# Expert token gather given a second buffer: the gather of the next item lands beside the live tile and a GpSimd copy moves it in

A Trainium2 kernel in raw Bass, reviewed for correctness before it was run.

## The reference

~~~python
import jax, jax.numpy as jnp
from jax import lax
import numpy as np
D_MODEL = 1024
BATCH = 1
SEQ = 1024
DEPTH = 1
DEC_BATCH = 1
DEC_SEQ = 32
PAST_LEN = 128
CHUNK = 64
PLE_DIM = 256
MIX_WIDTH = D_MODEL
CONV_CH = MIX_WIDTH // 2
POOL_CH = MIX_WIDTH - CONV_CH
CONV_K = 31
POOL_WINDOWS = (2, 4, 8, 16)
N_POOL_GROUPS = len(POOL_WINDOWS)
POOL_GROUP = POOL_CH // N_POOL_GROUPS
POOL_HIST = max(POOL_WINDOWS) - 1
IN_COLS = 2 * CONV_CH + POOL_CH
N_EXPERT_GROUPS = 4
EXPERTS_PER_GROUP = 8
N_EXPERTS = N_EXPERT_GROUPS * EXPERTS_PER_GROUP
TOP_K = 2
D_EXPERT = D_MODEL // 2
DISPATCH_BLOCK = 128
EPS = 1e-6
kernel_name = "hybrid_conv_pool_hmoe_stream_step"
def rmsnorm(x, g):
    xf = x.astype(jnp.float32)
    y = xf * lax.rsqrt(jnp.mean(xf * xf, axis=-1, keepdims=True) + EPS)
    return (y * g.astype(jnp.float32)).astype(x.dtype)
def layernorm(x, g, b):
    xf = x.astype(jnp.float32)
    mu = jnp.mean(xf, axis=-1, keepdims=True)
    xc = xf - mu
    y = xc * lax.rsqrt(jnp.mean(xc * xc, axis=-1, keepdims=True) + EPS)
    return (y * g.astype(jnp.float32) + b.astype(jnp.float32)).astype(x.dtype)
def causal_dwconv(a_ext, w, b):
    y = lax.conv_general_dilated(
        a_ext, w.astype(a_ext.dtype)[:, None, :], window_strides=(1,), padding='VALID',
        dimension_numbers=('NWC', 'WIO', 'NWC'), feature_group_count=a_ext.shape[-1])
    return y + b.astype(a_ext.dtype)
def multiscale_pool(u_ext, pos0, w_lin, scale):
    n, L, C = u_ext.shape
    T = L - POOL_HIST
    uf = u_ext.astype(jnp.float32)
    cs = jnp.concatenate([jnp.zeros((n, 1, C), jnp.float32), jnp.cumsum(uf, axis=1)], axis=1)
    pos = pos0 + jnp.arange(T)
    outs = []
    for g, w in enumerate(POOL_WINDOWS):
        sl = slice(g * POOL_GROUP, (g + 1) * POOL_GROUP)
        wsum = cs[:, POOL_HIST + 1:POOL_HIST + 1 + T, sl] - cs[:, POOL_HIST + 1 - w:POOL_HIST + 1 - w + T, sl]
        cnt = jnp.minimum(w, pos + 1).astype(jnp.float32)[None, :, None]
        outs.append(wsum / cnt - uf[:, POOL_HIST:, sl])
    pooled = jnp.stack(outs, axis=2)
    mixed = jnp.einsum('ntgc,gcd->ntgd', pooled, w_lin.astype(jnp.float32)).reshape(n, T, C)
    return (mixed * scale.astype(jnp.float32)).astype(u_ext.dtype)
def hier_moe(h, w_rg, b_rg, w_re, b_re, w_gate, w_up, w_down):
    T, D = h.shape
    hf = h.astype(jnp.float32)
    g_logits = hf @ w_rg.astype(jnp.float32) + b_rg.astype(jnp.float32)
    g_prob = jax.nn.softmax(g_logits, axis=-1)
    g_sel = jnp.argmax(g_logits, axis=-1)
    g_w = jnp.take_along_axis(g_prob, g_sel[:, None], axis=1)
    e_logits = (hf @ w_re.astype(jnp.float32) + b_re.astype(jnp.float32)).reshape(T, N_EXPERT_GROUPS, EXPERTS_PER_GROUP)
    e_logits = jnp.take_along_axis(e_logits, g_sel[:, None, None], axis=1)[:, 0]
    e_val, e_idx = lax.top_k(e_logits, TOP_K)
    gate = (jax.nn.softmax(e_val, axis=-1) * g_w).reshape(-1)
    eid = (g_sel[:, None] * EXPERTS_PER_GROUP + e_idx).reshape(-1)
    tok = jnp.broadcast_to(jnp.arange(T)[:, None], (T, TOP_K)).reshape(-1)
    A = T * TOP_K
    order = jnp.argsort(eid)
    eid_s, tok_s, gate_s = eid[order], tok[order], gate[order]
    counts = jnp.zeros((N_EXPERTS,), jnp.int32).at[eid].add(1)
    start = jnp.cumsum(counts) - counts
    padded = (counts + DISPATCH_BLOCK - 1) // DISPATCH_BLOCK * DISPATCH_BLOCK
    pend = jnp.cumsum(padded)
    pstart = pend - padded
    slot = pstart[eid_s] + jnp.arange(A) - start[eid_s]
    n_blocks = (A + N_EXPERTS * (DISPATCH_BLOCK - 1) + DISPATCH_BLOCK - 1) // DISPATCH_BLOCK
    slot_tok = jnp.zeros((n_blocks * DISPATCH_BLOCK,), jnp.int32).at[slot].set(tok_s)
    blk_e = jnp.minimum(jnp.searchsorted(pend, jnp.arange(n_blocks) * DISPATCH_BLOCK, side='right'), N_EXPERTS - 1)
    xb = h[slot_tok].reshape(n_blocks, DISPATCH_BLOCK, D)
    def expert_block(args):
        xe, e = args
        hid = jax.nn.silu(xe @ w_gate[e]) * (xe @ w_up[e])
        return hid @ w_down[e]
    yb = lax.map(expert_block, (xb, blk_e)).reshape(-1, D)
    contrib = yb[slot] * gate_s[:, None].astype(h.dtype)
    return jnp.zeros_like(h).at[tok_s].add(contrib)
def trunk(x, p, conv_hist, pool_hist, pos0, params):
    (g_mix, w_in, w_dw, b_dw, g_conv_ln, b_conv_ln, w_pw, b_pw, w_pool, pool_scale, w_out,
     g_ffn, w_route_group, b_route_group, w_route_expert, b_route_expert,
     w_exp_gate, w_exp_up, w_exp_down, g_ple, w_ple_gate, b_ple_gate, w_ple_proj, g_final) = params
    n, T, D = x.shape
    conv_new, pool_new = [], []
    for i in range(DEPTH):
        h = rmsnorm(x, g_mix[i])
        z = h @ w_in[i]
        a = z[..., :CONV_CH] * jax.nn.sigmoid(z[..., CONV_CH:2 * CONV_CH])
        u = z[..., 2 * CONV_CH:]
        a_ext = jnp.concatenate([conv_hist[i].astype(a.dtype), a], axis=1)
        u_ext = jnp.concatenate([pool_hist[i].astype(u.dtype), u], axis=1)
        conv_new.append(a_ext[:, -(CONV_K - 1):])
        pool_new.append(u_ext[:, -POOL_HIST:])
        c = jax.nn.silu(layernorm(causal_dwconv(a_ext, w_dw[i], b_dw[i]), g_conv_ln[i], b_conv_ln[i]))
        o_a = c @ w_pw[i] + b_pw[i]
        o_b = multiscale_pool(u_ext, pos0, w_pool[i], pool_scale[i])
        x = x + jnp.concatenate([o_a, o_b], axis=-1) @ w_out[i]
        h2 = rmsnorm(x, g_ffn[i])
        x = x + hier_moe(h2.reshape(n * T, D), w_route_group[i], b_route_group[i], w_route_expert[i],
                         b_route_expert[i], w_exp_gate[i], w_exp_up[i], w_exp_down[i]).reshape(n, T, D)
        gate = jax.nn.sigmoid(rmsnorm(x, g_ple[i]) @ w_ple_gate[i] + b_ple_gate[i])
        x = x + gate * (p[i].astype(x.dtype) @ w_ple_proj[i])
    return rmsnorm(x, g_final), jnp.stack(conv_new), jnp.stack(pool_new)
def setup_inputs(seed: int = 0) -> dict:
    key = jax.random.key(seed)
    ks = iter(jax.random.split(key, 40))
    f32 = jnp.float32
    def nrm(shape, scale):
        return jax.random.normal(next(ks), shape, f32) * scale
    def gain(shape):
        return 1.0 + 0.01 * jax.random.normal(next(ks), shape, f32)
    return {
        "x_prompt": nrm((BATCH, SEQ, D_MODEL), 1.0),
        "x_sample": nrm((DEC_BATCH, DEC_SEQ, D_MODEL), 1.0),
        "state_conv": nrm((DEPTH, DEC_BATCH, CONV_K - 1, CONV_CH), 0.5),
        "state_pool": nrm((DEPTH, DEC_BATCH, POOL_HIST, POOL_CH), 0.5),
        "p_prompt": nrm((DEPTH, BATCH, SEQ, PLE_DIM), 1.0),
        "p_sample": nrm((DEPTH, DEC_BATCH, DEC_SEQ, PLE_DIM), 1.0),
        "g_mix": gain((DEPTH, D_MODEL)),
        "w_in": nrm((DEPTH, D_MODEL, IN_COLS), D_MODEL ** -0.5),
        "w_dw": nrm((DEPTH, CONV_K, CONV_CH), CONV_K ** -0.5),
        "b_dw": nrm((DEPTH, CONV_CH), 0.02),
        "g_conv_ln": gain((DEPTH, CONV_CH)),
        "b_conv_ln": nrm((DEPTH, CONV_CH), 0.02),
        "w_pw": nrm((DEPTH, CONV_CH, CONV_CH), CONV_CH ** -0.5),
        "b_pw": nrm((DEPTH, CONV_CH), 0.02),
        "w_pool": nrm((DEPTH, N_POOL_GROUPS, POOL_GROUP, POOL_GROUP), POOL_GROUP ** -0.5),
        "pool_scale": 1.0 + 0.1 * jax.random.normal(next(ks), (DEPTH, POOL_CH), f32),
        "w_out": nrm((DEPTH, MIX_WIDTH, D_MODEL), MIX_WIDTH ** -0.5),
        "g_ffn": gain((DEPTH, D_MODEL)),
        "w_route_group": nrm((DEPTH, D_MODEL, N_EXPERT_GROUPS), D_MODEL ** -0.5),
        "b_route_group": nrm((DEPTH, N_EXPERT_GROUPS), 0.01),
        "w_route_expert": nrm((DEPTH, D_MODEL, N_EXPERTS), D_MODEL ** -0.5),
        "b_route_expert": nrm((DEPTH, N_EXPERTS), 0.01),
        "w_exp_gate": nrm((DEPTH, N_EXPERTS, D_MODEL, D_EXPERT), D_MODEL ** -0.5),
        "w_exp_up": nrm((DEPTH, N_EXPERTS, D_MODEL, D_EXPERT), D_MODEL ** -0.5),
        "w_exp_down": nrm((DEPTH, N_EXPERTS, D_EXPERT, D_MODEL), D_EXPERT ** -0.5),
        "g_ple": gain((DEPTH, D_MODEL)),
        "w_ple_gate": nrm((DEPTH, D_MODEL, D_MODEL), D_MODEL ** -0.5),
        "b_ple_gate": nrm((DEPTH, D_MODEL), 0.02),
        "w_ple_proj": nrm((DEPTH, PLE_DIM, D_MODEL), PLE_DIM ** -0.5),
        "g_final": gain((D_MODEL,)),
    }
def reference(x_prompt, x_sample, state_conv, state_pool, p_prompt, p_sample,
              g_mix, w_in, w_dw, b_dw, g_conv_ln, b_conv_ln, w_pw, b_pw, w_pool, pool_scale, w_out,
              g_ffn, w_route_group, b_route_group, w_route_expert, b_route_expert,
              w_exp_gate, w_exp_up, w_exp_down, g_ple, w_ple_gate, b_ple_gate, w_ple_proj, g_final):
    assert x_sample.shape[1] <= CHUNK
    params = (g_mix, w_in, w_dw, b_dw, g_conv_ln, b_conv_ln, w_pw, b_pw, w_pool, pool_scale, w_out,
              g_ffn, w_route_group, b_route_group, w_route_expert, b_route_expert,
              w_exp_gate, w_exp_up, w_exp_down, g_ple, w_ple_gate, b_ple_gate, w_ple_proj, g_final)
    nb = x_prompt.shape[0]
    zero_conv = jnp.zeros((DEPTH, nb, CONV_K - 1, CONV_CH), x_prompt.dtype)
    zero_pool = jnp.zeros((DEPTH, nb, POOL_HIST, POOL_CH), x_prompt.dtype)
    y_prompt, conv_p, pool_p = trunk(x_prompt, p_prompt, zero_conv, zero_pool, 0, params)
    y_sample, conv_s, pool_s = trunk(x_sample, p_sample, state_conv, state_pool, PAST_LEN, params)
    return (y_prompt, y_sample, conv_p, pool_p, conv_s, pool_s)
_drawn_inputs = setup_inputs
def setup_inputs(seed=0):
    import zlib
    import numpy as np
    out = dict(_drawn_inputs(seed))
    spreads = {}
    factors = {'g_mix': 18.466,
     'g_conv_ln': 32.461,
     'b_conv_ln': 18.303,
     'b_route_group': 19.754,
     'b_route_expert': 50.24,
     'g_ple': 200.0,
     'b_ple_gate': 200.0,
     'g_final': 200.0,
     'state_pool': 14.784,
     'b_dw': 5.055,
     'b_pw': 8.0,
     'g_ffn': 8.0,
     'p_prompt': 3.3,
     'p_sample': 3.255,
     'w_ple_gate': 4.699,
     'w_ple_proj': 3.289}
    for name, (base, spread) in spreads.items():
        noise = np.random.default_rng([zlib.crc32(name.encode()), seed]).standard_normal(out[name].shape)
        drawn = base * np.exp(spread * noise) if base else spread * noise
        out[name] = __import__('jax').numpy.asarray(drawn.astype(out[name].dtype))
    for name, factor in factors.items():
        out[name] = (out[name] * factor).astype(out[name].dtype)
    return out
~~~

## The kernel before

This version passed the check below.

Parts that the change does not touch are left out, as marked.

~~~python
from contextlib import ExitStack
import concourse.bass as bass
from concourse import mybir
F32, F32R = mybir.dt.float32, mybir.dt.float32r
BF16, I32 = mybir.dt.bfloat16, mybir.dt.int32
ACT, ALU, AX = mybir.ActivationFunctionType, mybir.AluOpType, mybir.AxisListType
P = 128
D, SEQ, DEC, CH = 1024, 1024, 32, 512
PLE, TAPS, POOL_HIST, POOL_GROUPS = 256, 31, 15, 4
CONV_HIST = TAPS - 1
GROUPS, PER_GROUP, D_EXP = 4, 8, 512
EXPERTS = GROUPS * PER_GROUP
EPS = 1e-6
KD = D // P
KE = D_EXP // P
KC = CH // P
GAP = 32
SAMPLE = SEQ + GAP
TILES = (SAMPLE + DEC + P - 1) // P
ROWS = TILES * P
COLS = SAMPLE + DEC
CHUNKS = 3
CHUNK_AT = (0, 384, 640, COLS)
assert GAP >= CONV_HIST
P_BDW, P_GLN, P_BLN, P_BPW, P_SCALE = TAPS, TAPS + 1, TAPS + 2, TAPS + 3, TAPS + 4
P_CHIST = TAPS + 5
P_PHIST = P_CHIST + CONV_HIST
P_ALL = P_PHIST + POOL_HIST
BLOCK, SIDES = 64, P // 64
QUAD = 32
QUARTERS, TURNS = P // QUAD, BLOCK // QUAD
MAX_BLOCKS = (SEQ + DEC + BLOCK - 1) // BLOCK
MAX_EXTRA = 2 * (SEQ + DEC) // BLOCK
ITEMS = EXPERTS + MAX_EXTRA
PIECE = 2048
SLOTS = 3
FIXED = 3
assert FIXED == QUARTERS - 1
LINE = 8
LINES = -(-ITEMS // LINE)
FIRST = 1 << 22
NEAREST = 1.5 * BLOCK * 2 ** 23
LATE = 4
# ... lines 44 to 47 left out
GU, DOWN = (0, 1, 2, 3), (4, 5)
PIECES = GU + DOWN
LANDED = (16,) * len(PIECES)
USED_AT = (0, 0, 1, 1, 2, 3)
# ... lines 52 to 54 left out
        src = S.w_experts[m][0, e, :, :].rearrange("o (p h c) n -> p (o h) (c n)", p=P, h=2)[:, h, :]
    else:
        first = 2 * P * (s - DOWN[0])
        src = S.w_experts[2][0, e, first:first + 2 * P, :].rearrange("o (p k) n -> p (o k n)", p=P)
    eng.dma_start(dst, src).then_inc(loaded, 16)
def load_piece(eng, S, s, n, slot, e):
    if type(n) is not int or n >= 2:
        eng.wait_ge(S.raw_loaded[s], (n - 1) * LANDED[s])
    if type(n) is not int:
        eng.sem_inc(S.waits_met, 1)
    if type(n) is not int or n >= 3:
        eng.wait_ge(S.w_ready[s], n - 1)
    if type(n) is not int:
        eng.sem_inc(S.waits_met, 1)
    piece_from(eng, S, s, S.raw[:, slot, s, :], e, S.raw_loaded[s])
def copy_piece(eng, S, n, s, items):
    eng.wait_ge(S.raw_loaded[s], n * LANDED[s])
    eng.wait_ge(S.w_used[USED_AT[s]], items)
    raw = S.raw[:, bass.ds((n + 1) % 2, 1), s, :]
    copy = eng.copy if s in (0, 2, 4) else eng.tensor_copy
    copy(S.work[s][:, :], raw).then_inc(S.w_ready[s], 1)
def gather_tokens(pool, S, i):
    if type(i) is int and i == 0:
        ids = [S.item_tokens[:, g, 0:1] for g in range(TURNS)]
    else:
        pool.tensor_copy(S.ids[:, :], S.item_tokens[:, :, bass.ds(i, 1)].rearrange("p g o -> p (g o)")).then_inc(S.ids_ready, 1)
        pool.wait_ge(S.ids_ready, i)
        pool.sem_inc(S.waits_met, 1)
        ids = [S.ids[:, g:g + 1] for g in range(TURNS)]
    for g in range(TURNS):
        pool.indirect_dma_start(out=S.x_tokens[:, g, :], out_offset=None,
                                in_=S.h2_rows.rearrange("t (q n) -> (t q) n", q=QUARTERS),
                                in_offset=bass.IndirectOffsetOnAxis(ap=ids[g], axis=0)).then_inc(S.x_gathered, 16)
def gate_lo(dve, S, s):
    dve.tensor_tensor(S.ple_lo[s][:, :], S.raw[:, 1, s, :], S.ple_hi[s][:, :].bitcast(F32), ALU.subtract).then_inc(S.ple_split, 1)
def gather_y(pool, S, t):
    for k, (dst, got) in enumerate(((S.room[0:2], S.y1_in), (S.room[2:4], S.y2_in))):
        pool.indirect_dma_start(out=dst[t % 2], out_offset=None, in_=S.y_rows[:, :],
                                in_offset=bass.IndirectOffsetOnAxis(ap=S.out_row[:, k, t:t + 1], axis=0)).then_inc(got[t % 2], 16)
def late_project(pe, S, t, ps, halves=(0, 1)):
    pe.wait_ge(S.proj_w_loaded, 32)
    for h in halves:
        for k in range(PLE // P):
            half = slice(h * 512, (h + 1) * 512)
            last = pe.matmul(ps[:, half], S.p_late[:, t - LATE, k, :], S.late_w[:, k, half], start=(k == 0), stop=(k == PLE // P - 1))
    if halves[-1] == 1:
        last.then_inc(S.late_projected, 1)
def late_leave(act, S, t, ps):
    act.wait_ge(S.late_projected, t - LATE + 1)
    act.activation(S.late_rows[t - LATE], ps, ACT.Copy).then_inc(S.late_left, 1)
class Shared:
    pass
PARTS = ("g", "a", "u")
PART_AT = {"a": 0, "g": CH, "u": 2 * CH}
KH = KD // 2
HALF = D // 2
BATCHES = tuple((t,) for t in range(TILES))
DEEP = 6
GROUP_TILES = ((0,), (1, 2), (3, 4), (5, 6), (7, 8))
GROUPS_A = 3
PARTED = len(GROUP_TILES)
SPLIT = 5 * P
BLOCKS = 2 * KC
BLOCK_ORDER = (0, 1, 2, 4, 5, 6, 7, 3)
POOL_TAPS = (12,) * KC + (14,) * KC
VEC_TAPS = tuple(TAPS - n for n in POOL_TAPS)
TAPS_BEFORE = tuple(sum(POOL_TAPS[:v]) for v in range(2 * KC))
ADDS_BEFORE = tuple(sum(POOL_TAPS[:v]) - v for v in range(2 * KC))
STEPS_BEFORE = tuple(sum(VEC_TAPS[:v]) - v for v in range(2 * KC))
# ... lines 124 to 129 left out
def front(nc, S, i):
    A_PAD, U_PAD = CONV_HIST, POOL_HIST
# ... lines 132 to 138 left out
    with ExitStack() as ctx:
        sb = lambda n, s, d=F32, at=ctx: at.enter_context(nc.sbuf_tensor(n, s, d))
        sem = lambda n: S.stack.enter_context(nc.semaphore(n))
# ... lines 142 to 153 left out
        with ExitStack() as first:
# ... lines 155 to 163 left out
            inv, count = sb("window_by_count", [P, POOL_GROUPS, 16], F32, first), sb("count", [P, 16], F32, first)
            rows = sb("param_rows", [P_ALL, CH], F32, first)
            tail = sb("state_tail", [P, KC, 90], F32, first)
        wo_hi = sb("w_out_hi", [P, KD, D], F32R)
# ... lines 168 to 188 left out
        bank = [ctx.enter_context(nc.psum_tensor(f"bank{b}", [P, 512], F32)) for b in range(5)]
        taps_bank = ctx.enter_context(nc.psum_tensor("taps_bank", [P, 1024], F32))
# ... lines 191 to 220 left out
        with nc.Block(no_gpsimd_drain=True) as block:
            @block.sync
            def _(sp):
# ... lines 224 to 246 left out
                for at, part in ((0, i["w_dw"][0]), (P_BDW, i["b_dw"]), (P_GLN, i["g_conv_ln"]), (P_BLN, i["b_conv_ln"]),
                                 (P_BPW, i["b_pw"]), (P_SCALE, i["pool_scale"]), (P_CHIST, i["state_conv"][0, 0]),
                                 (P_PHIST, i["state_pool"][0, 0])):
                    sp.dma_start(rows[at:at + part.shape[0], :], part).then_inc(par_loaded, 16)
                load_w(0, "u")
                for t in range(DEEP, TILES):
# ... lines 253 to 414 left out
            def _(act):
# ... lines 416 to 443 left out
                def us(c, n):
                    q = c * CHUNKS + n
                    if c > 0 and n == 0:
                        act.wait_ge(pool_done, c)
                    act.wait_ge(z_ready["u"], q + 1)
# ... lines 449 to 496 left out
                def o_to_hi(m, first, last):
                    if m == 1 and first == 0:
                        act.wait_ge(wo_split, 2)
                    if m >= 2 and first == 0:
# ... lines 501 to 745 left out
            def _(dve):
# ... lines 747 to 827 left out
                def variance(m):
                    dve.wait_ge(var_sum, m + 1)
                    for j, t in enumerate(GROUP_TILES[m]):
                        n = rows_of[t]
                        dve.tensor_scalar(ln_var[0:n, t:t + 1], var_bank[0:n, j:j + 1], EPS, None, ALU.add).then_inc(var_ready, 1)
                def diagonals(m):
                    dve.wait_ge(ln_ready, GROUP_TILES[m][-1] + 1)
# ... lines 835 to 875 left out
                for g in range(POOL_GROUPS):
                    dve.tensor_scalar(inv[:, g, :], count[:, :], float(2 << g), None, ALU.min).then_inc(inv_step, 1)
                dve.wait_ge(inv_step, 1 + POOL_GROUPS)
                dve.reciprocal(inv[:, :, :], inv[:, :, :]).then_inc(inv_step, 1)
                dve.wait_ge(inv_step, 2 + POOL_GROUPS)
                for g in range(POOL_GROUPS):
                    dve.tensor_scalar(inv[:, g, :], inv[:, g, :], float(2 << g), None, ALU.mult).then_inc(inv_step, 1)
                dve.wait_ge(inv_step, 2 + 2 * POOL_GROUPS)
                mean(0)
# ... lines 885 to 1364 left out
def tables(sb):
    T, E = TILES, EXPERTS
# ... lines 1367 to 1378 left out
def routing_tables(pool, S):
# ... lines 1380 to 1385 left out
    iota(t.own_lane[:, :], [[0, 1]], 0, BLOCK)
    iota(t.own_ids[:, :], [[0, 1]], 0, QUARTERS)
    iota(t.spread[:, 0:2], [[1, 2]], 0, 0)
    iota(t.spread[:, 2:].rearrange("p (a b) -> p a b", b=6), [[1, 5], [5, 6]], 2, 0)
    iota(t.tie_row[:, :], [[-1, E]], 0, 0)
    iota(t.tie_col[:, :], [[0, 1]], 0, -1)
    iota(t.tile_ids.rearrange("p (k t) j -> p k t j", k=2), [[0, 2], [QUARTERS * P, T], [0, LINE]], 0, 0)
    iota(t.expert_row[:, :], [[0, P]], 0, 1)
    pool.memset(t.valid[:, :, :], 1.0)
    pool.memset(t.valid_by_block[:, :, :], float(BLOCK))
    pool.memset(t.own_quarter[:, :], float(QUARTERS - 1))
    pool.memset(t.first_row[:, :, 0:T - 1], 0.0)
    iota(t.first_row[:, :, T - 1], [[0, 2]], 0, 1)
# ... lines 1399 to 1402 left out
    for e in range(FIXED):
        pool.memset(t.tie_row[:, e:e + 1], float(FIRST >> e))
        quarter = QUARTERS - 1 - e
        pool.affine_select(out=t.own_quarter[:, :], in_=t.own_quarter[:, :], compare_op=ALU.is_ge, fill=float(quarter - 1),
                           base=-quarter * QUAD, pattern=[[0, 1]], channel_multiplier=1)
# ... lines 1408 to 1410 left out
    pool.affine_select(out=t.tri[:, :], in_=t.tri[:, :], compare_op=ALU.is_gt, fill=0.0,
                       base=0, pattern=[[1, P]], channel_multiplier=-1)
    for rows in (t.valid, t.valid_by_block):
        pool.affine_select(out=rows[:, :, T - 1], in_=rows[:, :, T - 1], compare_op=ALU.is_ge, fill=0.0,
                           base=-GAP, pattern=[[0, 2]], channel_multiplier=1).then_inc(made, 1)
    pool.wait_ge(made, 3 + FIXED)
    for rows in (t.valid, t.valid_by_block):
        pool.affine_select(out=rows[:, :, T - 1], in_=rows[:, :, T - 1], compare_op=ALU.is_ge, fill=0.0,
                           base=GAP + DEC - 1, pattern=[[0, 2]], channel_multiplier=-1)
    by_line = lambda lines, step: [[LINE * step, lines], [0, 2 * T], [step, LINE]]
# ... lines 1421 to 1423 left out
def routing(nc, S):
    T, E, G, C8 = TILES, EXPERTS, GROUPS, PER_GROUP
    with ExitStack() as ctx:
        sb = lambda n, s, d=F32: ctx.enter_context(nc.sbuf_tensor(n, s, d))
        sem = lambda n: S.stack.enter_context(nc.semaphore(n))
# ... lines 1429 to 1450 left out
        flat = t32[:, :, :, :].rearrange("p b a j -> p (b a j)")
        item_list, tokens_low = flat[0:BLOCK, 0:ITEMS], flat[:, P:P + TURNS * ITEMS].rearrange("p (g i) -> p g i", g=TURNS)
        quarters = S.x_tokens[:, :, 0:P]
        out_rows = sb("out_rows_low", [P, 2 * T])
        ended, owner, n1 = sb("ended", [P, E]), sb("owner", [P, 1]), sb("n1", [P, 1])
        owners = sb("owner_columns", [P, P])
        ps_rank = ctx.enter_context(nc.psum_tensor("ps_rank", [P, E // LINE, T, LINE], F32))
        ps_tot = ctx.enter_context(nc.psum_tensor("ps_tot", [P, T, E], F32))
        ps_items = ctx.enter_context(nc.psum_tensor("ps_items", [P, LINES * LINE], F32))
# ... lines 1460 to 1462 left out
        ps_expert = S.route_bank[:, 0:E]
        ps_ids = ps_rank[:, :, :, :].rearrange("p b t j -> p (b t j)")[:, 0:TURNS * ITEMS].rearrange("p (g i) -> p g i", g=TURNS)
        KP = PLE // P
        p_t = [sb(f"p_turned{j}", [P, KP, P]) for j in range(2)]
        ps_pt = [ctx.enter_context(nc.psum_tensor(f"ps_pt{j}", [P, KP, P], F32)) for j in range(2)]
        ps_proj = ctx.enter_context(nc.psum_tensor("ps_proj", [P, D], F32))
# ... lines 1469 to 1475 left out
        with nc.Block(no_gpsimd_drain=True) as block:
# ... lines 1477 to 1488 left out
            def _(pool):
                for g in range(TURNS):
                    copied = pool.tensor_copy(quarters[:, g, :].rearrange("p (q b) -> p q b", b=QUAD),
                                              S.ident[:, g * QUAD:(g + 1) * QUAD].unsqueeze(1).to_broadcast([P, QUARTERS, QUAD]))
                copied.then_inc(quarters_set, 1)
                pool.wait_ge(S.h2_stored[0], 16 * ((T + 1) // 2))
                pool.wait_ge(S.tokens_ready, 1)
                gather_tokens(pool, S, 0)
            @block.scalar
            def _(act):
# ... lines 1499 to 1528 left out
            def _(pe):
# ... lines 1530 to 1562 left out
                def list_tokens(j):
                    for a in range(2 * T):
                        last = pe.matmul(ps_items[0:BLOCK, :], row_parts[j][:, a, :], at_item[:, :, a, :],
                                         start=(j == 0 and a == 0), stop=(j == 1 and a == 2 * T - 1))
                    return last
                turn_p(0)
# ... lines 1569 to 1599 left out
                pe.wait_ge(quarters_set, 1)
                for g in range(TURNS):
                    last = pe.matmul(ps_ids[:, g, :], quarters[0:BLOCK, g, :], item_list[:, :], start=True, stop=True)
                last.then_inc(placed, 1)
# ... lines 1604 to 1609 left out
            def _(dve):
# ... lines 1611 to 1615 left out
                tt = lambda o, a, b, op: step(dve.tensor_tensor(o, a, b, op))
                ts = lambda o, a, s1, s2, o1, o2=None: step(
                    dve.tensor_scalar(o, a, s1, s2, o1) if o2 is None else dve.tensor_scalar(o, a, s1, s2, o1, o2))
                stt = lambda o, a, s, b, o1, o2: step(dve.scalar_tensor_tensor(o, a, s, b, o1, o2))
                red = lambda o, a, op: step(dve.tensor_reduce(o, a, AX.X, op))
# ... lines 1621 to 1645 left out
                tt(lines_of(ohs[:, :, :]), oh[:, :, 0:T, :], oh[:, :, T:, :], ALU.add)
                dve.sem_inc(to_rank, 1)
                tt(g4[:, :, :], lg[:, :, 0:G], bc(best[:, :].unsqueeze(2), [P, T, G]), ALU.subtract)
                tt(m2[:, :], m2[:, :], m1[:, :], ALU.subtract)
                dve.sem_inc(to_exp, 1)
                tt(kept[:, :, :], tab.first_row[:, :, :], v2, ALU.mult)
                tt(kept[:, :, :], tab.first_row[:, :, :], kept[:, :, :], ALU.subtract)
                dve.wait_ge(ranked, 1)
                stt(key_col[0:E, :], ps_count_col, float(E), tab.tie_col[0:E, :], ALU.mult, ALU.add)
                stt(key_row[0:E, :], ps_count_row, float(E), tab.tie_row[0:E, :], ALU.mult, ALU.add)
                ts(above[0:E, :], key_row[0:E, :], key_col[0:E, :], None, ALU.is_gt)
                red(place[0:E, :], above[0:E, :], ALU.add)
                stt(spread_at[0:E, :], tab.idx[0:E, :], place[0:E, :], tab.spread[0:E, :], ALU.is_equal, ALU.mult)
                red(order[0:E, :], spread_at[0:E, :], ALU.add)
                ts(order_diag[0:E, :], S.ident[0:E, 0:E], order[0:E, :], None, ALU.mult)
                step(dve.tensor_copy(count_col[0:E, :], ps_count_col))
                dve.sem_inc(to_rank, 1)
                ts(over[0:E, :], tab.limit[0:E, :], count_col[0:E, :], None, ALU.is_lt)
                red(blocks_of[0:E, :], over[0:E, :], ALU.add)
                ts(block_rows[0:E, :], S.ones[0:E, :], blocks_of[0:E, :], 1.0, ALU.mult, ALU.add)
                dve.wait_ge(ranked, 2)
                ts(tab.sums[0:E, 0:E], ps_order, order[0:E, :], float(BLOCK), ALU.is_gt, ALU.mult)
                dve.sem_inc(to_rank, 1)
                ts(tab.sums[0:E, E:2 * E], ps_order, order[0:E, :], float(BLOCK), ALU.is_ge, ALU.mult)
                ts(at_order[0:E, :], tab.idx[0:E, :], order[0:E, :], None, ALU.is_equal)
                dve.sem_inc(to_rank, 1)
                dve.wait_ge(ranked, 3)
                runs = lambda ap: ap.rearrange("p b (k t) j -> p b k (t j)", k=2)
# ... lines 1674 to 1681 left out
                tt(at_row[:, :, :, :], tab.lanes[:, :, :, :], of_lines(row[:, :, :], BLOCK // LINE), ALU.is_equal)
                ts(lines_of(row_parts[0][:, :, :]), at_row[:, :, :, :], tab.own_ids[:, :], None, ALU.mult)
                tt(at_item[:, :, :, :], tab.numbers[:, :, :, :], of_lines(item[:, :, :], LINES), ALU.is_equal)
                dve.sem_inc(to_place, 1)
                tt(lines_of(row_parts[1][:, :, :]), at_row[:, :, :, :], of_lines(tab.tile_ids[:, :, :], BLOCK // LINE), ALU.mult)
                dve.sem_inc(to_place, 1)
                dve.wait_ge(ranked, 4)
                ends, total = ps_ends[:, 0:E], ps_ends[:, E:E + 1]
                ts(ended[:, :], ends, tab.own_lane[:, :], None, ALU.is_le)
                ts(n1[:, :], total, 1.0 / BLOCK, -1.0, ALU.mult, ALU.add)
                red(owner[:, :], ended[:, :], ALU.add)
                step(dve.tensor_copy(owners[:, :], bc(owner[:, :], [P, P])))
                dve.sem_inc(to_place, 1)
                dve.wait_ge(placed, 1)
                step(dve.tensor_copy(item_list[:, :], ps_items[0:BLOCK, 0:ITEMS]))
                dve.sem_inc(to_place, 1)
                step(dve.tensor_copy(S.last_item[:, :], n1[:, :]))
                tt(out_rows[:, :], slot[:, :], kept[:, :, :].rearrange("p k t -> p (k t)"), ALU.add)
                dve.wait_ge(placed, 3)
                ts(tokens_low[:, :, :], ps_ids, tab.own_quarter[:, :], None, ALU.add)
                step(dve.tensor_copy(S.item_tokens[:, :, :], tokens_low[:, :, :]))
                dve.sem_inc(S.tokens_ready, 1)
                step(dve.tensor_copy(S.out_row[:, :, :].rearrange("p k t -> p (k t)"), out_rows[:, :]))
                dve.wait_ge(ranked, 5)
                step(dve.tensor_copy(S.expert_at[:, :], ps_expert))
                step(dve.tensor_copy(S.item_expert[:, :], flat_tot[:, 0:ITEMS + 1]))
                dve.wait_ge(exp_ready, 2)
                red(gw[:, :], g4[:, :, :], ALU.add)
                step(dve.reciprocal(gw[:, :], gw[:, :]))
                ts(best[:, :], m2[:, :], 1.0, None, ALU.add)
                step(dve.reciprocal(best[:, :], best[:, :]))
                tt(S.gate[:, 0, :], best[:, :], gw[:, :], ALU.mult)
                tt(S.gate[:, 1, :], S.gate[:, 0, :], m2[:, :], ALU.mult)
def experts(nc, S, ple_gate, ple_proj, gains):
    with ExitStack() as ctx:
        sb = lambda n, s, d=F32: ctx.enter_context(nc.sbuf_tensor(n, s, d))
        sem = lambda n: S.stack.enter_context(nc.semaphore(n))
        work, w_ready, w_used = S.work, S.w_ready, S.w_used
        x = S.x_tokens
        x_t = sb("x_turned", [P, KD, BLOCK])
        act_g, hid = sb("act_gate", [P, D_EXP // SIDES]), sb("hidden", [P, D_EXP // SIDES])
        h_t = sb("h_turned", [P, KE // SIDES, P])
        y, y_end = sb("y_tile", [P, D // SIDES]), sb("y_tile_end", [P, D // SIDES])
        psum = lambda n, s: ctx.enter_context(nc.psum_tensor(n, s, F32))
        ps_gu = psum("ps_gate_up", [P, 2, D_EXP // SIDES])
        ps_h, ps_y = psum("ps_h", [P, KE, P])[:, 0:KE // SIDES, :], psum("ps_y", [P, D // SIDES])
        ps_late = [psum(f"ps_late{j}", [P, D])[:, :] for j in range(2)]
        S.ps_late = ps_late[1]
        x_gathered = S.x_gathered
        x_turned = sem("x_turned")
        silu_ready, hid_ready, hid_turned, ht_ready = (sem(n) for n in ("silu_ready", "hid_ready", "hid_turned", "ht_ready"))
        y_left, y_stored = sem("y_left"), sem("y_stored")
        final_of = lambda eng: eng.value_load(S.last_item[0:1, 0:1], min_val=EXPERTS - 1, max_val=ITEMS - 1)
        expert_of = lambda eng, i: eng.value_load(S.item_expert[0:1, bass.ds(i, 1)], min_val=0, max_val=EXPERTS - 1)
        side = [slice(j * BLOCK, (j + 1) * BLOCK) for j in range(SIDES)]
        share = lambda width, j: slice(j * width // SIDES, (j + 1) * width // SIDES)
        with nc.Block(no_gpsimd_drain=True) as block:
            @block.sync
            def _(sp):
                for s in PIECES:
                    load_piece(sp, S, s, 2, 1, slice(2, 3))
                sp.dma_start(S.late_w[:, :, :], ple_proj).then_inc(S.proj_w_loaded, 16)
                def load_set(n, slot):
                    e = sp.value_load(S.expert_at[0:1, bass.ds(n, 1) if type(n) is not int else slice(n, n + 1)],
                                      min_val=0, max_val=EXPERTS - 1)
                    for s in PIECES:
                        load_piece(sp, S, s, n, slot, bass.ds(e, 1))
                half = FIXED + (EXPERTS - FIXED) // 4 * 2
                with sp.Fori(FIXED, half, 2) as n:
                    for odd in range(2):
                        load_set(n + odd, odd)
                for rows, src, loaded in zip((S.g_ple_rows, S.b_ple_rows, S.g_final_rows), gains,
                                             (S.g_ple_loaded, S.ple_rows_loaded, S.ple_rows_loaded)):
                    sp.dma_start(rows[:, :], src.partition_broadcast(P)).then_inc(loaded, 16)
                with sp.Fori(half, EXPERTS - 1, 2) as n:
                    for odd in range(2):
                        load_set(n + odd, odd)
                load_set(EXPERTS - 1, 0)
                for s in range(4):
                    sp.wait_ge(w_ready[s], EXPERTS - 1)
                    sp.wait_ge(S.raw_loaded[s], LANDED[s] * (EXPERTS - 1))
                    sp.dma_start(S.raw[:, 1, s, :].rearrange("p (k n) -> p k n", n=D), ple_gate[:, 2 * s:2 * s + 2, :])\
                      .then_inc(S.raw_loaded[s], 16)
                for s in DOWN:
                    sp.wait_ge(w_ready[s], EXPERTS - 1)
                for j in range(SLOTS):
                    sp.wait_ge(S.proj_stored[j], 16 * len(range(j, LATE, SLOTS)))
                sp.wait_ge(S.x2_stored[2], 16 * (TILES // 3))
                sp.dma_start(S.x2_in[0], S.x2_rows[0:P, :]).then_inc(S.x2_loaded[0], 16)
            @block.gpsimd
            def _(pool):
                n_last = final_of(pool)
                def gather(i):
                    pool.wait_ge(S.x_gathered, i * 16 * TURNS)
                    pool.wait_ge(x_turned, i)
                    pool.sem_inc(S.waits_met, 1)
                    gather_tokens(pool, S, i)
                gather(1)
                with pool.Fori(1, n_last) as i:
                    gather(i + 1)
                pool.wait_ge(S.ple_split, 4)
                pool.wait_ge(y_stored, n_last * 16 * SIDES + 32 * SIDES)
                pool.sem_inc(S.waits_met, 1)
                gather_y(pool, S, 0)
            @block.scalar
            def _(act):
                end = final_of(act)
                def take(now, before, slots, items):
                    with act.If(now != before):
                        for s in slots:
                            copy_piece(act, S, now, s, items)
                def leave_y(i, to=y):
                    act.wait_ge(w_used[USED_AT[DOWN[1]]], i + 1)
                    if to is y:
                        act.wait_ge(y_stored, i * 16 * SIDES + 16 * SIDES)
                    act.activation(to[:, :], ps_y[:, :], ACT.Copy).then_inc(y_left, 1)
                def store_y(i, of=y):
                    act.wait_ge(y_left, i + 2)
                    for j in range(SIDES):
                        act.dma_start(S.y_rows[bass.ds(i * BLOCK, BLOCK), share(D, j)], of[side[j], :])\
                           .then_inc(y_stored, 16)
                def iteration(i, first=False, final=False):
                    e = 0 if first else expert_of(act, i)
                    if not final:
                        later = expert_of(act, i + 1)
                        take(later, e, GU[0:1], i + 1)
                    act.wait_ge(w_used[USED_AT[GU[3]]], i + 1)
                    act.activation(act_g[:, :], ps_gu[:, 0, :], ACT.Silu).then_inc(silu_ready, 1)
                    if not final:
                        take(later, e, GU[2:3], i + 1)
                    if not first:
                        take(e, expert_of(act, i - 1), DOWN[0:1], i)
                        leave_y(i - 1)
                        if not final:
                            store_y(i - 1)
                    act.wait_ge(hid_turned, i + 1)
# ... lines 1818 to 1820 left out
                def gate_hi(s):
                    act.wait_ge(S.raw_loaded[s], LANDED[s] * (EXPERTS - 1) + 16)
                    act.wait_ge(w_ready[s], EXPERTS)
                    act.activation(S.ple_hi[s][:, :], S.raw[:, 1, s, :], ACT.Copy).then_inc(S.ple_hi_ready, 1)
                act.sem_inc(y_left, 1)
                act.sem_inc(y_stored, 16 * SIDES)
                iteration(0, first=True)
                with act.Fori(1, end) as i:
                    iteration(i)
                iteration(end, final=True)
                leave_y(end, y_end)
                store_y(end, y_end)
                gate_hi(2)
                late_leave(act, S, LATE, ps_late[1])
                gate_hi(3)
                late_leave(act, S, LATE + 1, ps_late[0])
            @block.vector
            def _(dve):
                end = final_of(dve)
                def take(now, before, slots, items):
                    with dve.If(now != before):
                        for s in slots:
                            copy_piece(dve, S, now, s, items)
                def turn_x(i):
                    dve.wait_ge(x_gathered, i * 16 * TURNS + 16 * TURNS)
                    for g in range(TURNS):
                        turn = dve.transpose(x_t[:, :, g * QUAD:(g + 1) * QUAD], x[:, g, :].rearrange("p (e c) -> p c e", c=KD))
                    turn.then_inc(x_turned, 1)
                def iteration(i, first=False, final=False):
                    e = 0 if first else expert_of(dve, i)
                    if not final:
                        later = expert_of(dve, i + 1)
                        take(later, e, GU[1:2], i + 1)
                    dve.wait_ge(silu_ready, i + 1)
                    dve.tensor_tensor(hid[:, :].rearrange("p (c n) -> p c n", c=2), ps_gu[:, 1, :].rearrange("p (n c) -> p c n", c=2),
                                      act_g[:, :].rearrange("p (n c) -> p c n", c=2), ALU.mult).then_inc(hid_ready, 1)
                    if not final:
                        turn_x(i + 1)
                        take(later, e, GU[3:4], i + 1)
                    if not first:
                        take(e, expert_of(dve, i - 1), DOWN[1:2], i)
                turn_x(0)
                iteration(0, first=True)
                with dve.Fori(1, end) as i:
                    iteration(i)
                iteration(end, final=True)
# ... lines 1867 to 1879 left out
            def _(pe):
                end = final_of(pe)
                def gate_up(i, e, first=False):
                    pe.wait_ge(x_turned, i + 1)
                    if not first:
                        pe.wait_ge(hid_ready, i)
                    if first:
                        pe.wait_ge(S.first_loaded[0], sum(LANDED[s] for s in GU))
                    for h in range(2):
                        pair = slice(2 * h, 2 * h + 2)
                        for s in GU[pair]:
                            if first:
                                pe.sem_inc(w_ready[s], 1)
                            else:
                                pe.wait_ge(w_ready[s], e + 1)
# ... lines 1895 to 1921 left out
                for s in DOWN:
                    pe.sem_inc(w_ready[s], 1)
                with pe.Fori(1, end) as i:
                    gate_up(i, expert_of(pe, i))
# ... lines 1926 to 1935 left out
def embedding_gate(nc, S, y_prompt, y_sample):
    T, LAST = TILES, TILES - 1
# ... lines 1938 to 1945 left out
    with ExitStack() as ctx:
        sb = lambda n, s, d=F32: ctx.enter_context(nc.sbuf_tensor(n, s, d))
        sem = lambda n: S.stack.enter_context(nc.semaphore(n))
# ... lines 1949 to 1956 left out
        psum = lambda n, s: ctx.enter_context(nc.psum_tensor(n, s, F32))
# ... lines 1958 to 1972 left out
        with nc.Block() as block:
            @block.sync
            def _(sp):
# ... lines 1976 to 1983 left out
                def store(t):
                    for j, cols in enumerate(cols_out(t)):
                        sp.wait_ge(out_ready, n_out(t, j))
                        dst = y_prompt[0, t * P:(t + 1) * P, cols] if t < LAST else y_sample[0, :, cols]
                        rows = slice(0, P) if t < LAST else slice(GAP, GAP + DEC)
                        sp.dma_start(dst, out[t % 2][rows, cols]).then_inc(out_stored[t % 2], 16)
                load_x2(1)
                load_proj(0)
# ... lines 1992 to 2003 left out
            def _(pool):
                def fetch(t):
                    if t >= 2:
                        pool.wait_ge(y1_in[t % 2], loads_of(t - 2))
                        pool.wait_ge(y2_in[t % 2], loads_of(t - 2))
                        pool.wait_ge(x3_ready, done_in(t - 2))
                    pool.sem_inc(S.waits_met, 1)
                    gather_y(pool, S, t)
                def power(j, t):
# ... lines 2013 to 2067 left out
            def _(dve):
                def combine(t, j):
# ... lines 2070 to 2085 left out
                    if t > 0:
                        dve.wait_ge(turned, half_tiles + done_in(t - 1))
                    if t == 0 and j == 0:
                        dve.wait_ge(S.g_ple_loaded, 16)
                    dve.tensor_tensor(h3[:, cols], x3[s][:, cols], g_rows[:, cols], ALU.mult).then_inc(h3_ready, 1)
# ... lines 2091 to 2208 left out
def build(nc, i, o):
    S = Shared()
    S.x2_rows = nc.dram_tensor("x2_rows", [ROWS, D], F32).ap()
    S.h2_rows = nc.dram_tensor("h2_rows", [ROWS, D], F32).ap()
    S.proj_rows = nc.dram_tensor("proj_rows", [ROWS, D], F32).ap()
    S.y_rows = nc.dram_tensor("y_rows", [ITEMS * BLOCK, D], F32).ap()
    S.conv_p, S.pool_p, S.conv_s, S.pool_s = o["conv_p"], o["pool_p"], o["conv_s"], o["pool_s"]
    with ExitStack() as whole:
        S.stack = whole
        sb = lambda n, s, d=F32, at=whole: at.enter_context(nc.sbuf_tensor(n, s, d))
# ... lines 2219 to 2221 left out
        S.mix_w_loaded = whole.enter_context(nc.semaphore("mix_w_loaded"))
        S.p_cleared, S.p_loaded, S.sample_loaded, S.proj_w_loaded = (
            whole.enter_context(nc.semaphore(n)) for n in ("p_cleared", "p_loaded", "p_sample_loaded", "proj_w_loaded"))
        S.waits_met = whole.enter_context(nc.semaphore("waits_met"))
        S.routed = whole.enter_context(nc.semaphore("routed"))
        S.squared, S.mean_ready, S.rstd_ready = (
            [whole.enter_context(nc.semaphore(f"{n}{j}")) for j in range(2)] for n in ("squared", "mean_ready", "rstd_ready"))
        S.turned, S.hi_ready, S.lo_ready, S.sig_ready = (
            whole.enter_context(nc.semaphore(n)) for n in ("turned", "hi_ready", "lo_ready", "sig_ready"))
        S.proj_loaded = [whole.enter_context(nc.semaphore(f"proj_loaded{j}")) for j in range(2)]
        S.x2_loaded = [whole.enter_context(nc.semaphore(f"x2_loaded{j}")) for j in range(3)]
        S.raw_loaded, S.w_ready, S.w_used = (
            [whole.enter_context(nc.semaphore(f"{n}{s}")) for s in range(k)] for n, k in (("raw_loaded", 6), ("w_ready", 6), ("w_used", 4)))
        S.ple_hi_ready, S.ple_split = (whole.enter_context(nc.semaphore(n)) for n in ("ple_hi_ready", "ple_split"))
# ... lines 2236 to 2243 left out
        S.first_loaded = [whole.enter_context(nc.semaphore(f"first_{n}_loaded")) for n in ("gate_up", "down")]
        S.tables_made = whole.enter_context(nc.semaphore("tables_made"))
# ... lines 2246 to 2257 left out
        S.state_stored, S.y_cleared = (whole.enter_context(nc.semaphore(n)) for n in ("state_stored", "y_cleared"))
        S.room = [region[:, j * D:(j + 1) * D] for j in range(12)]
        S.w_in = i["w_in"][0].rearrange("(k p) n -> p k n", p=P)
        with ExitStack() as routed:
            S.route_bank = routed.enter_context(nc.psum_tensor("ps_route", [P, 512], F32))
# ... lines 2263 to 2274 left out
            S.ids_ready, S.tokens_ready, S.x_gathered = (
                whole.enter_context(nc.semaphore(n)) for n in ("ids_ready", "tokens_ready", "x_gathered"))
            S.p_late = sb("p_late", [P, TILES - LATE, PLE // P, P])
            S.late_projected, S.late_left = whole.enter_context(nc.semaphore("late_projected")), whole.enter_context(nc.semaphore("late_left"))
            blocks = lambda w: w[0].rearrange("(k p) n -> p k n", p=P)
            S.proj_stored = [whole.enter_context(nc.semaphore(f"proj_stored{j}")) for j in range(SLOTS)]
# ... lines 2281 to 2284 left out
        S.ple_rows_loaded, S.g_ple_loaded = (whole.enter_context(nc.semaphore(n)) for n in ("ple_rows_loaded", "g_ple_loaded"))
        S.y1_in, S.y2_in = ([whole.enter_context(nc.semaphore(f"{n}{j}")) for j in range(2)] for n in ("y1_gathered", "y2_gathered"))
        experts(nc, S, blocks(i["w_ple_gate"]), blocks(i["w_ple_proj"]), (i["g_ple"][0], i["b_ple_gate"][0], i["g_final"]))
        embedding_gate(nc, S, o["y_prompt"], o["y_sample"])
_OUTS = {
# ... lines 2290 to 2292 left out
def kernel(**inputs):
# ... lines 2294 to 2298 left out
    ins = {n: nc.dram_tensor(n, a.shape, mybir.dt.from_np(a.dtype), kind="ExternalInput").ap() for n, a in arrays.items()}
    outs = {n: nc.dram_tensor(n, s, F32, kind="ExternalOutput").ap() for n, s in _OUTS.items()}
# ... lines 2301 to 2304 left out
~~~

## The change

The indirect gather of an item's token rows previously could not start until the transposes of the preceding item had finished reading `S.x_tokens`. The change gathers items from 1 onward into a new buffer, `x_next`, so that the DMA latency overlaps the preceding item's work. When the rows have landed and `x_turned` shows the live tile is free, GpSimd copies `x_next` into `x` and raises `x_moved`. The Vector engine's `turn_x` waits on `x_moved` for these items, while item 0 is still gathered directly into `S.x_tokens`.

~~~diff
--- before.py
+++ after.py
@@ -72,18 +72,18 @@
     eng.wait_ge(S.w_used[USED_AT[s]], items)
     raw = S.raw[:, bass.ds((n + 1) % 2, 1), s, :]
     copy = eng.copy if s in (0, 2, 4) else eng.tensor_copy
     copy(S.work[s][:, :], raw).then_inc(S.w_ready[s], 1)
-def gather_tokens(pool, S, i):
+def gather_tokens(pool, S, i, x_next=None):
     if type(i) is int and i == 0:
-        ids = [S.item_tokens[:, g, 0:1] for g in range(TURNS)]
+        ids, rows = [S.item_tokens[:, g, 0:1] for g in range(TURNS)], S.x_tokens
     else:
         pool.tensor_copy(S.ids[:, :], S.item_tokens[:, :, bass.ds(i, 1)].rearrange("p g o -> p (g o)")).then_inc(S.ids_ready, 1)
         pool.wait_ge(S.ids_ready, i)
         pool.sem_inc(S.waits_met, 1)
-        ids = [S.ids[:, g:g + 1] for g in range(TURNS)]
+        ids, rows = [S.ids[:, g:g + 1] for g in range(TURNS)], x_next
     for g in range(TURNS):
-        pool.indirect_dma_start(out=S.x_tokens[:, g, :], out_offset=None,
+        pool.indirect_dma_start(out=rows[:, g, :], out_offset=None,
                                 in_=S.h2_rows.rearrange("t (q n) -> (t q) n", q=QUARTERS),
                                 in_offset=bass.IndirectOffsetOnAxis(ap=ids[g], axis=0)).then_inc(S.x_gathered, 16)
 def gate_lo(dve, S, s):
     dve.tensor_tensor(S.ple_lo[s][:, :], S.raw[:, 1, s, :], S.ple_hi[s][:, :].bitcast(F32), ALU.subtract).then_inc(S.ple_split, 1)
@@ -1716,9 +1716,9 @@
     with ExitStack() as ctx:
         sb = lambda n, s, d=F32: ctx.enter_context(nc.sbuf_tensor(n, s, d))
         sem = lambda n: S.stack.enter_context(nc.semaphore(n))
         work, w_ready, w_used = S.work, S.w_ready, S.w_used
-        x = S.x_tokens
+        x, x_next = S.x_tokens, sb("x_tokens_next", [P, TURNS, D // QUARTERS])
         x_t = sb("x_turned", [P, KD, BLOCK])
         act_g, hid = sb("act_gate", [P, D_EXP // SIDES]), sb("hidden", [P, D_EXP // SIDES])
         h_t = sb("h_turned", [P, KE // SIDES, P])
         y, y_end = sb("y_tile", [P, D // SIDES]), sb("y_tile_end", [P, D // SIDES])
@@ -1727,9 +1727,9 @@
         ps_h, ps_y = psum("ps_h", [P, KE, P])[:, 0:KE // SIDES, :], psum("ps_y", [P, D // SIDES])
         ps_late = [psum(f"ps_late{j}", [P, D])[:, :] for j in range(2)]
         S.ps_late = ps_late[1]
         x_gathered = S.x_gathered
-        x_turned = sem("x_turned")
+        x_turned, x_moved = sem("x_turned"), sem("x_moved")
         silu_ready, hid_ready, hid_turned, ht_ready = (sem(n) for n in ("silu_ready", "hid_ready", "hid_turned", "ht_ready"))
         y_left, y_stored = sem("y_left"), sem("y_stored")
         final_of = lambda eng: eng.value_load(S.last_item[0:1, 0:1], min_val=EXPERTS - 1, max_val=ITEMS - 1)
         expert_of = lambda eng, i: eng.value_load(S.item_expert[0:1, bass.ds(i, 1)], min_val=0, max_val=EXPERTS - 1)
@@ -1771,15 +1771,22 @@
             @block.gpsimd
             def _(pool):
                 n_last = final_of(pool)
                 def gather(i):
-                    pool.wait_ge(S.x_gathered, i * 16 * TURNS)
+                    if type(i) is not int:
+                        pool.wait_ge(x_moved, i - 1)
+                    gather_tokens(pool, S, i, x_next)
+                def move(i):
+                    pool.wait_ge(S.x_gathered, i * 16 * TURNS + 16 * TURNS)
+                    pool.sem_inc(S.waits_met, 1)
                     pool.wait_ge(x_turned, i)
                     pool.sem_inc(S.waits_met, 1)
-                    gather_tokens(pool, S, i)
+                    pool.tensor_copy(x[:, :, :], x_next[:, :, :]).then_inc(x_moved, 1)
                 gather(1)
                 with pool.Fori(1, n_last) as i:
+                    move(i)
                     gather(i + 1)
+                move(n_last)
                 pool.wait_ge(S.ple_split, 4)
                 pool.wait_ge(y_stored, n_last * 16 * SIDES + 32 * SIDES)
                 pool.sem_inc(S.waits_met, 1)
                 gather_y(pool, S, 0)
@@ -1841,9 +1848,12 @@
                     with dve.If(now != before):
                         for s in slots:
                             copy_piece(dve, S, now, s, items)
                 def turn_x(i):
-                    dve.wait_ge(x_gathered, i * 16 * TURNS + 16 * TURNS)
+                    if type(i) is int and i == 0:
+                        dve.wait_ge(x_gathered, 16 * TURNS)
+                    else:
+                        dve.wait_ge(x_moved, i)
                     for g in range(TURNS):
                         turn = dve.transpose(x_t[:, :, g * QUAD:(g + 1) * QUAD], x[:, g, :].rearrange("p (e c) -> p c e", c=KD))
                     turn.then_inc(x_turned, 1)
                 def iteration(i, first=False, final=False):
~~~

## The check

The check is the build for the chip, then a run in the instruction-level simulator with its race detector on. The run must end, and the outputs must be finite and agree with the reference within bounds. The ways it can end:

A. it passes
B. a data race: two accesses to the same memory (SBUF, PSUM or DRAM) that nothing orders, a PSUM bank conflict among them
C. a semaphore race: a wait that different increments can meet, or an increment or clear that is not ordered with a wait and can change what the wait sees
D. deadlock or hang: instructions wait on each other for ever, whether the build finds the cycle, the simulator stops, or the run times out
E. NaN or inf turns up in an output or on the way
F. wrong values: finite, but they differ from the reference by more than the check allows
G. a read of memory that was never written or still holds another tile's data, or an access out of bounds
H. the build refuses the kernel: no space, an operand or instruction that the hardware rules do not allow, or a check of the builder such as low-precision accumulation
I. the chip stops the program with an error

## The review, before the run

`TURNS` is 64/32 = 2, so each gather issues two indirect DMAs and adds 32 to `x_gathered`.

**`x_gathered` at the start (least trust).** Gather 0 is issued at the end of the routing block by `gather_tokens(pool, S, 0)`. No line shown waits for it on GpSimd before gather 1 is issued. The routing block is opened with `no_gpsimd_drain=True`, and engines meeting at its end would not show that a DMA has landed.

The experts block then runs `gather(1)`. Since 1 is an int, the guard `if type(i) is not int:` skips its only wait. `gather_tokens` waits only for `ids_ready` at 1, which its own id copy raises. Both DMAs of gather 1 can therefore be issued while both DMAs of gather 0 are in flight, all four adding to `x_gathered`.

The Vector engine waits with `dve.wait_ge(x_gathered, 16 * TURNS)`, which is 32. Sixty-four increments may now be outstanding: 32 from gather 0 and 32 from gather 1. A mixture can meet the wait, for example 20 and 12, leaving part of `x` unwritten when the transpose reads it.

The Trainium skill's DMA page says that queue order does not order completions, and that two in-flight DMAs sharing a semaphore can satisfy a wait early. The old gather began with `pool.wait_ge(S.x_gathered, i * 16 * TURNS)`, so gather 1 started only after the count reached 32. That line is gone from the path of item 1.

The rest of the kernel keeps a semaphore to one load group in flight where a partial count is waited on. `load_piece` waits for `(n - 1) * LANDED[s]` although slots alternate, and the y gathers use one semaphore per parity.

**`x_gathered` in the loop.** `move(i)` waits for 32i + 32 before `gather(i + 1)` is issued, so later gathers are serialized. Only items 0 and 1 overlap.

**`x_next`.** The DMA of gather i+1 writes it after `pool.wait_ge(x_moved, i - 1)`, evaluated with i+1, so the copy of item i has finished. `move` reads it after the full count for its item. Safe.

**`x`.** `move(i)` overwrites it after `x_turned` reaches i, which means `turn_x(i-1)` has completed. `turn_x(i)` reads after `x_moved` reaches i. Safe for i >= 1. The read for item 0 inherits the doubtful wait above.

**`S.ids`.** Gather 0 reads `S.item_tokens` directly. For later items, `move(i)` waits for the gather that used `S.ids` before it is rewritten. `ids_ready` rises once per gather and matches i. Safe.

**Trip counts.** GpSimd does `gather(1)`, then `move(i)` and `gather(i + 1)` for i from 1 to n_last-1, then `move(n_last)`. That makes n_last moves. The Vector engine turns items 0 through end, with item end turned in iteration end-1. Besides its wait on `x_gathered` for the two gathers already issued, `move(1)` needs only `x_turned` at 1, supplied by `turn_x(0)`. No cycle.

**Layout, values and initialization.** `x_next` is `[P, 2, 256]` fp32 like the live view, and both DMAs fill all 128 partitions. The copy is fp32 to fp32 between SBUF tensors, legal on GpSimd, with no PSUM operand. If gather 0 lands first, values are unchanged.

**Space and reused memory.** The buffer adds 2 KiB per partition and one semaphore. The visible expert-phase buffers suggest room, but omitted allocations prevent a full count. `x_next` may overlay memory freed by earlier phases. Existing reads such as `expert_of` after routing already depend on engines meeting at the block boundary.

**Other register waits.** `copy_piece` already has a register wait directly before a copy with a dynamic slice, so the new wait in `gather` is not unusual.

Finite values could come out right in one timing, but the ordering is not established, and the race detector should object to the wait at 32 first. The read of `x` against gather 0's write is the accompanying data race.

Chances: A 12%, B 8%, C 70%, D 2%, E 1%, F 2%, G 1%, H 3%, I 1%.

Forecast: C.

## The result

The version failed with a semaphore race.

~~~text
SemaphoreRace: Pool (I-4690) increments semaphore 212:x_gathered from 32 to 48 and is not ordered after DVE (I-5069)'s wait for it >= 32, which can be met by Pool (I-3979) (incremented it to 16), Pool (I-3982) (incremented it to 32) and also by Pool (I-3982) (incremented it to 32) and this update: on hardware the wait may pass after either.
~~~

## The repair

A later version passed the same check. Against the failing version:

~~~diff
--- before.py
+++ after.py
@@ -67,30 +67,30 @@
     if type(n) is not int:
         eng.sem_inc(S.waits_met, 1)
     piece_from(eng, S, s, S.raw[:, slot, s, :], e, S.raw_loaded[s])
 def copy_piece(eng, S, n, s, items):
     eng.wait_ge(S.raw_loaded[s], n * LANDED[s])
     eng.wait_ge(S.w_used[USED_AT[s]], items)
     raw = S.raw[:, bass.ds((n + 1) % 2, 1), s, :]
     copy = eng.copy if s in (0, 2, 4) else eng.tensor_copy
     copy(S.work[s][:, :], raw).then_inc(S.w_ready[s], 1)
-def gather_tokens(pool, S, i, x_next=None):
+def gather_tokens(pool, S, i, x_next=None, landed=None):
     if type(i) is int and i == 0:
         ids, rows = [S.item_tokens[:, g, 0:1] for g in range(TURNS)], S.x_tokens
     else:
         pool.tensor_copy(S.ids[:, :], S.item_tokens[:, :, bass.ds(i, 1)].rearrange("p g o -> p (g o)")).then_inc(S.ids_ready, 1)
         pool.wait_ge(S.ids_ready, i)
         pool.sem_inc(S.waits_met, 1)
         ids, rows = [S.ids[:, g:g + 1] for g in range(TURNS)], x_next
     for g in range(TURNS):
         pool.indirect_dma_start(out=rows[:, g, :], out_offset=None,
                                 in_=S.h2_rows.rearrange("t (q n) -> (t q) n", q=QUARTERS),
-                                in_offset=bass.IndirectOffsetOnAxis(ap=ids[g], axis=0)).then_inc(S.x_gathered, 16)
+                                in_offset=bass.IndirectOffsetOnAxis(ap=ids[g], axis=0)).then_inc(landed or S.x_gathered, 16)
 def gate_lo(dve, S, s):
     dve.tensor_tensor(S.ple_lo[s][:, :], S.raw[:, 1, s, :], S.ple_hi[s][:, :].bitcast(F32), ALU.subtract).then_inc(S.ple_split, 1)
 def gather_y(pool, S, t):
     for k, (dst, got) in enumerate(((S.room[0:2], S.y1_in), (S.room[2:4], S.y2_in))):
         pool.indirect_dma_start(out=dst[t % 2], out_offset=None, in_=S.y_rows[:, :],
                                 in_offset=bass.IndirectOffsetOnAxis(ap=S.out_row[:, k, t:t + 1], axis=0)).then_inc(got[t % 2], 16)
 def late_project(pe, S, t, ps, halves=(0, 1)):
     pe.wait_ge(S.proj_w_loaded, 32)
     for h in halves:
@@ -1722,19 +1722,19 @@
         act_g, hid = sb("act_gate", [P, D_EXP // SIDES]), sb("hidden", [P, D_EXP // SIDES])
         h_t = sb("h_turned", [P, KE // SIDES, P])
         y, y_end = sb("y_tile", [P, D // SIDES]), sb("y_tile_end", [P, D // SIDES])
         psum = lambda n, s: ctx.enter_context(nc.psum_tensor(n, s, F32))
         ps_gu = psum("ps_gate_up", [P, 2, D_EXP // SIDES])
         ps_h, ps_y = psum("ps_h", [P, KE, P])[:, 0:KE // SIDES, :], psum("ps_y", [P, D // SIDES])
         ps_late = [psum(f"ps_late{j}", [P, D])[:, :] for j in range(2)]
         S.ps_late = ps_late[1]
         x_gathered = S.x_gathered
-        x_turned, x_moved = sem("x_turned"), sem("x_moved")
+        x_turned, x_moved, next_landed = sem("x_turned"), sem("x_moved"), sem("next_landed")
         silu_ready, hid_ready, hid_turned, ht_ready = (sem(n) for n in ("silu_ready", "hid_ready", "hid_turned", "ht_ready"))
         y_left, y_stored = sem("y_left"), sem("y_stored")
         final_of = lambda eng: eng.value_load(S.last_item[0:1, 0:1], min_val=EXPERTS - 1, max_val=ITEMS - 1)
         expert_of = lambda eng, i: eng.value_load(S.item_expert[0:1, bass.ds(i, 1)], min_val=0, max_val=EXPERTS - 1)
         side = [slice(j * BLOCK, (j + 1) * BLOCK) for j in range(SIDES)]
         share = lambda width, j: slice(j * width // SIDES, (j + 1) * width // SIDES)
         with nc.Block(no_gpsimd_drain=True) as block:
             @block.sync
             def _(sp):
@@ -1768,21 +1768,21 @@
                     sp.wait_ge(S.proj_stored[j], 16 * len(range(j, LATE, SLOTS)))
                 sp.wait_ge(S.x2_stored[2], 16 * (TILES // 3))
                 sp.dma_start(S.x2_in[0], S.x2_rows[0:P, :]).then_inc(S.x2_loaded[0], 16)
             @block.gpsimd
             def _(pool):
                 n_last = final_of(pool)
                 def gather(i):
                     if type(i) is not int:
                         pool.wait_ge(x_moved, i - 1)
-                    gather_tokens(pool, S, i, x_next)
+                    gather_tokens(pool, S, i, x_next, next_landed)
                 def move(i):
-                    pool.wait_ge(S.x_gathered, i * 16 * TURNS + 16 * TURNS)
+                    pool.wait_ge(next_landed, i * 16 * TURNS)
                     pool.sem_inc(S.waits_met, 1)
                     pool.wait_ge(x_turned, i)
                     pool.sem_inc(S.waits_met, 1)
                     pool.tensor_copy(x[:, :, :], x_next[:, :, :]).then_inc(x_moved, 1)
                 gather(1)
                 with pool.Fori(1, n_last) as i:
                     move(i)
                     gather(i + 1)
                 move(n_last)
~~~

## Which parts matter

Each of these was run through the same check:

- only the part of the repair at lines 76 to 76 (from `def gather_tokens(pool, S, i, x_next=None):`) of the failing version: failed with a semaphore race, as before
- only the part of the repair at lines 1731 to 1731 (from `x_turned, x_moved = sem("x_turned"), sem("x_moved")`) of the failing version: failed with a semaphore race, as before
- the repair without its part at lines 87 to 87 (from `in_offset=bass.IndirectOffsetOnAxis(ap=ids[g], axis=0)).then_inc(S.x_g`) of the failing version: failed with a semaphore race, as before
- the repair without its part at lines 1777 to 1779 (from `gather_tokens(pool, S, i, x_next)`) of the failing version: failed with a semaphore race, as before

## Why

The fault is that two gathers may be in flight on one semaphore while a reader waits for a partial total.

Each gather issues `TURNS` = 64/32 = 2 indirect DMAs, each with `.then_inc(S.x_gathered, 16)`. Gather 0 is issued at the end of the routing block by `gather_tokens(pool, S, 0)`. Its two DMAs raise the count to 16 and 32. They match I-3979 and I-3982 in the message.

The experts block on GpSimd loads `n_last` and calls `gather(1)`. The new guard `if type(i) is not int:` skips the only wait on `x_moved`, since 1 is an int. Inside `gather_tokens`, `pool.wait_ge(S.ids_ready, i)` is met by the id copy just in front of it. Nothing on this path waits for gather 0 to land or for the Vector engine to have seen it. The first DMA of gather 1 is the update "from 32 to 48", I-4690.

The only wait for 32 on `x_gathered` in the Vector engine's code as printed is `dve.wait_ge(x_gathered, 16 * TURNS)` in `turn_x(0)`, so that is I-5069. It should mean that both DMAs of gather 0 have landed. Four increments of 16 can now compete for it, of which the message names three. By the message, I-3982 with I-4690 already makes 32, without I-3979. The transpose could read `x` before all its rows arrive, when engine completions of gather 1 fill the count while part of gather 0 is still in flight.

The version before was safe because `gather` held `pool.wait_ge(S.x_gathered, i * 16 * TURNS)` and `pool.wait_ge(x_turned, i)` in front of every gather from item 1 onward. For item 1, the first waits for all 32 of gather 0, and the second waits for `turn_x(0)`, which comes after the Vector engine's wait. The change moved both into `move`, which runs after `gather(1)`. The later gathers remain ordered: `gather(2)` comes after `move(1)`, which waits for 64 and for `x_turned` at 1. Only the two DMAs of gather 1 are loose.

The repair gives `x_next` its own semaphore. `then_inc(landed or S.x_gathered, 16)` and `gather_tokens(pool, S, i, x_next, next_landed)` send every gather from item 1 onward to `next_landed`. `x_gathered` then receives 32 in all, from gather 0 alone, so the wait for 32 needs both DMAs whole. `move` counts without gather 0: `pool.wait_ge(next_landed, i * 16 * TURNS)`. Gather i+1 follows `move(i)`, so one gather at a time is in flight on `next_landed`. This is a cure and not a silencing, and it keeps the early start of gather 1.

The part runs agree. Without the `then_inc` line, or without the lines that pass `next_landed` and wait on it, the increments stay on `x_gathered` and the same race returns. The new parameter alone, or the new semaphore alone, changes no increment and fails as before. Those two only supply names that the other lines use; leaving either out was not run. The buffer `x_next`, the copy, `x_moved` and the Vector engine's wait on it are unchanged by the repair and are not the fault.

A smaller repair might put a wait for `x_gathered` at 32 on GpSimd in front of `gather(1)`, at the price of some overlap; not run. The evidence does not settle whether the simulator's own timing would have given wrong values. Nor does it show what the variant without the `then_inc` line would do past the race: its `move` waits on a semaphore that nothing raises.

## On a chip

Yes, it could do harm: the Trainium skill's DMA page says that DMAs are not ordered with one another and reports stale data on trn2 when two in flight shared one semaphore and the later one's engine completions filled the count. Here `turn_x(0)` could transpose stale bytes of `x` and give wrong results for item 0. That this kernel's timing would hit the window was not run.

## The review in hindsight

The forecast was right, and the message confirms the mechanism. The deciding step was reading the new guard with the literal argument: "Since 1 is an int, the guard `if type(i) is not int:` skips its only wait." From there the review counted 64 possible increments against a wait for 32, and it limited the fault to items 0 and 1.

Two points are imprecise. The review names only the old wait on `x_gathered` as the lost protection. The old `pool.wait_ge(x_turned, i)` also stood in front of gather 1 and placed it after the Vector engine's wait, which is the ordering the message speaks of.

The phrase "leaving part of `x` unwritten" is loose too: `quarters = S.x_tokens[:, :, 0:P]` was filled during routing, so those columns would hold old, finite data.

## What to carry to other kernels

When a second buffer lets a transfer start earlier, recount every wait on the completion semaphore with both transfers in flight. A wait for the first transfer's total is sound only if no later increment of that semaphore can arrive before all of the first transfer's own increments have. Give each in-flight buffer its own semaphore, and trace the peeled first trip separately, because a guard on the index type can drop its only wait.
